# A change to a kernel

A Trainium2 kernel in raw Bass. Each change is traced through the code before it is run; then its result is given, and at the end why.

## The inputs

From the reference program:

~~~python
D_MODEL = 1024
BATCH = 1
SEQ = 512
DEPTH = 2
N_MIXERS = 2
HEAD_DIM = 128
N_MAIN_HEADS = 12
N_MEM_HEADS = 4
N_MEM = 256
INNER = (N_MAIN_HEADS + N_MEM_HEADS) * HEAD_DIM
MAIN_W = N_MAIN_HEADS * HEAD_DIM
MEM_W = N_MEM_HEADS * HEAD_DIM
RET_KEY_DIM = HEAD_DIM // 2
BLOCK_Q = 128
RET_CHUNK = 128
ROPE_BASE = 10000.0
EPS = 1e-6
NEG = -1e30
FOX_IN = 3 * MAIN_W + N_MAIN_HEADS + MEM_W + INNER
RET_IN = 2 * N_MAIN_HEADS * RET_KEY_DIM + MAIN_W + MEM_W + INNER
N_FOX = len(range(0, DEPTH, N_MIXERS))
N_RET = len(range(1, DEPTH, N_MIXERS))
DEPTH_2 = 1
DILATED_PATTERNS = ((128, 1), (512, 4), (2048, 16))
N_GROUPS = len(DILATED_PATTERNS)
HEADS_PER_GROUP = 4
N_HEADS_A = N_GROUPS * HEADS_PER_GROUP
QKV_WIDTH = N_HEADS_A * HEAD_DIM
ATTN_OUT = HEADS_PER_GROUP * HEAD_DIM
CONV_DIM = D_MODEL
CONV_WIDTH = 31
D_FF = 2816
FFN_CONV_WIDTH = 3
N_BUCKETS = 32
MAX_DISTANCE = 2048
IN_WIDTH = 3 * QKV_WIDTH + 2 * CONV_DIM + 2 * D_MODEL
RMS_EPS = 1e-6
LN_EPS = 1e-5
def setup_inputs(seed=0):
    out = dict(first_inputs(seed))
    for name, value in second_inputs(seed + 1).items():
        if name != "x":
            out[name + "_2"] = value
    return out
def setup_inputs(seed=0):
    import zlib
    import numpy as np
    out = dict(_drawn_inputs(seed))
    spreads = {}
    factors = {'mem_norm_g': 8.0, 'b_gate_2': 8.0, 'conv_ln_b_2': 3.381, 'ffn_conv_b_2': 3.38}
    for name, (base, spread) in spreads.items():
        noise = np.random.default_rng([zlib.crc32(name.encode()), seed]).standard_normal(out[name].shape)
        drawn = base * np.exp(spread * noise) if base else spread * noise
        out[name] = __import__('jax').numpy.asarray(drawn.astype(out[name].dtype))
    for name, factor in factors.items():
        out[name] = (out[name] * factor).astype(out[name].dtype)
    return out
~~~

## The kernel

This version passes the check below. Parts that the changes do not touch are left out, as marked.

~~~python
from contextlib import ExitStack
from typing import NamedTuple
import concourse.bass as bass
import numpy as np
from concourse import mybir
F32 = mybir.dt.float32
F32R = mybir.dt.float32r
BF16 = mybir.dt.bfloat16
ALU = mybir.AluOpType
ACT = mybir.ActivationFunctionType
AX = mybir.AxisListType.X
P = 128
S = 512
D = 1024
KC = D // P
NT = S // P
NMEM = 256
MT = NMEM // P
HEADS = 12
MEM_HEADS = 4
MAIN_W = HEADS * P
# ... lines 22 to 25 left out
DK = P // 2
# ... lines 27 to 32 left out
CONV = 31
FFC = 3
D_FF = 2816
FC = D_FF // P
# ... lines 37 to 48 left out
class Phase(NamedTuple):
# ... lines 50 to 58 left out
    def slot(self, par, b):
        return self.place(par, b) % RING
    def g(self, i, k):
        return i * self.ng + (self.G + k)
    def bank(self, k, i=0):
        return (i * self.ng + self.G + k) % 2
# ... lines 65 to 71 stand in the diff
        out[name] = Phase(B, G, nb, ng, HEADS if name == "fox" else 0)
        if name == "fox":
            out["val0"] = Phase(B + nb, G + ng, HEADS, 0)
            B += HEADS
        B += turns * nb
        G += turns * ng
# ... lines 78 to 83 stand in the diff
V_NORM, V_FINAL, V_MEM, V_BGATE, V_DWB, V_LNG, V_LNB = 0, 16, 24, 32, 48, 56, 64
V_MPRE, V_MPOST, V_FPRE, V_FPOST, V_ROWS = 72, 80, 88, 96, 104
V_FINALPRE, V_HALFGATE, V_COLS = 104, 112, 128
def build(nc, t, out):
    PH, TOTAL = phases()
    order = list(PH)
    ctx = ExitStack()
    with ctx:
        def sb(name, shape, dt=F32, scope=ctx):
            return scope.enter_context(nc.sbuf_tensor(name, shape, dt))
        def pb(name):
            return ctx.enter_context(nc.psum_tensor(name, [P, 512], F32))
        def sem(name):
            return ctx.enter_context(nc.semaphore(name))
        X = sb("X", [P, KC, S])
# ... lines 99 to 104 left out
        ident = sb("ident", [P, P])
        mean_d = sb("mean_d", [P, P])
        vec = sb("vec", [P, V_COLS])
        dwT = sb("dwT", [P, KC * CONV + 8])
        ffT = sb("ffT", [P, 4 * 2 * FC])
        rms = sb("rms", [P, S])
        acc = sb("acc", [P, S])
        sq = sb("sq", [P, S])
# ... lines 113 to 118 left out
        with ExitStack() as begin:
            xin = sb("xin", [P, NT, D], F32, begin)
            memin = sb("memin", [P, MT, D], F32, begin)
            dwrows = sb("dwrows", [CONV, D], F32, begin)
            ffrows = sb("ffrows", [2 * FC, 4, P], F32, begin)
# ... lines 124 to 130 stand in the diff
        with ExitStack() as one:
            with ExitStack() as kept:
                values = sb("values", [P, HEADS, S], F32, kept)
# ... lines 134 to 143 left out
            probs = sb("probs", [P, 1280], F32, one)
# ... lines 145 to 155 left out
        f_x, f_a, f_b, f_one = probs[0:HEADS, 0:S], probs[0:HEADS, S:2 * S], probsT[0:HEADS, 0:S], probsT[0:HEADS, S:2 * S]
# ... lines 157 to 200 left out
        proj = [pb(f"proj{i}") for i in range(2)]
        A = [pb(f"A{i}") for i in range(4)]
        PV = pb("PV")
        VT = pb("VT")
        piece = [*A, *proj, PV, VT]
        swapped = VT[:]
        x_bank = [*A, VT, PV, A[0], A[1]]
# ... lines 208 to 230 left out
        w_hi = sem("w_hi")
        w_lo = sem("w_lo")
        w_used = sem("w_used")
        evac = sem("evac")
        in_x = [sem(f"in_x{part}") for part in range(X_PARTS)]
        in_mem, in_vec, in_const = sem("in_mem"), sem("in_vec"), sem("in_const")
        in_rope, in_bucket, in_c, in_btab = sem("in_rope"), sem("in_bucket"), sem("in_c"), sem("in_btab")
        in_decay = [sem(f"in_decay{e}") for e in range(2)]
        act_turn, sp_turn, dve_turn = sem("act_turn"), sem("sp_turn"), sem("dve_turn")
# ... lines 240 to 245 stand in the diff
        b_made, b_out, o_last = sem("b_made"), sem("b_out"), sem("o_last")
        h_hi, h_ready = sem("h_hi"), sem("h_ready")
        sq_ready, sq2_ready, acc_done = sem("sq_ready"), sem("sq2_ready"), sem("acc_done")
        stats, rms_ready, sq2_scaled, sq2_summed = sem("stats"), sem("rms_ready"), sem("sq2_scaled"), sem("sq2_summed")
        f_step, f_act, c_ready = sem("f_step"), sem("f_act"), sem("c_ready")
# ... lines 251 to 257 left out
        v_summed, v_spread, v_rooted, v_kept = ([sem(x + str(L)) for L in range(2)] for x in ("v_summed", "v_spread", "v_rooted", "v_kept"))
# ... lines 259 to 268 left out
        x_squared, x_rooted, x_diag, x_spread = sem("x_squared"), sem("x_rooted"), sem("x_diag"), sem("x_spread")
        in_mask = sem("in_mask")
        sq_last, x_kept, x_added = sem("sq_last"), sem("x_kept"), sem("x_added")
        x_done, y_scaled, x_sq, x_sq_used = sem("x_done"), sem("y_scaled"), sem("x_sq"), sem("x_sq_used")
# ... lines 273 to 282 left out
            def mark(self, ins):
                ins.then_inc(self.s, 1)
                self.k += 1
            def settle(self):
                self.eng.wait_ge(self.s, self.base + self.k)
# ... lines 288 to 295 left out
        w_fox, w_ret, w_win = view(t["fox_w_in"][0]), view(t["ret_w_in"][0]), view(t["w_in_2"][0])
# ... lines 297 to 300 left out
        Z_FOX, QM_FOX = 3 * MAIN_W + HEADS + MEM_W, 3 * MAIN_W + HEADS
        V_RET, QM_RET, Z_RET = MAIN_W, 2 * MAIN_W, 2 * MAIN_W + MEM_W
# ... lines 303 to 310 stand in the diff
                L = int(name[-1])
                main, qm, zz = ((w_fox, QM_FOX, Z_FOX), (w_ret, QM_RET, Z_RET))[L]
                return ((main, i * P + qm, 0, 8), (w_kv[L], i * P, 0, 8), (w_kv[L], i * P + MEM_W, 0, 8),
                        (main, i * P + (zz + MAIN_W), 0, 8))[b]
            if name in ("wo0", "wo1"):
                return w_o[int(name[-1])], i * (2 * P) + (b % 2) * P, 8 * (b // 2), 8
            if name == "ret":
                return w_ret, i * P + b * HEADS * DK if b < 2 else i * (2 * P) + Z_RET + (b - 2) * P, 0, 8
            if name in ("val0", "val1"):
                w, col = ((w_fox, 2 * MAIN_W), (w_ret, V_RET))[int(name[-1])]
                return w, col + b // 4 * S, b % 4 * 2, 8
            if name == "glu":
                return w_win, i * P + (GLU0 + b * D), 0, 8
# ... lines 324 to 326 left out
            if name == "mix":
                return ((w_win, i * P + GATES0, 0, 8), (w_win, i * P + (GATES0 + D), 0, 8), (w_pw, i * P, 0, 8),
                        (w_ao, i * P, 0, 4))[b]
            if name == "out":
                return w_o2, i * (2 * P) + b * P, 0, 8
            if name == "up":
# ... lines 333 to 339 stand in the diff
            n = PH[name].n(i, b) + ahead
            if isinstance(n, int):
                of = next(x for x in reversed(order) if PH[x].B <= n)
# ... lines 343 to 352 left out
        def ret_place(e, j):
            bank, at = ((A[e], 0), (A[2 + e], 0), (PV, 2 * P * e), (A[2 + e], 3 * P))[j]
            return bank[:, at:at + S - j * P]
        ret_sum = (PV, A[0])
        others = (VT, PV, *proj)
# ... lines 358 to 364 left out
        def _(sp):
            def load(name, i, b, par=0):
                ph = PH[name]
                n, s = ph.n(i, b), ph.slot(par, b)
                w, col, row, rows = source(name, i, b)
                since(sp, w_used, n - (RING - 1))
                apart(sp, sp_turn)
                if name == "down":
                    sp.dma_start(wraw[s][:].rearrange("p c n -> p (c n)"), w[row * P:(row + 1) * P, :]).then_inc(w_landed[s], 16)
                elif name in ("val0", "val1"):
                    sp.dma_start(by_columns(wraw[s]), w[:, row:row + 2, col:col + S]).then_inc(w_landed[s], 16)
                else:
                    sp.dma_start(wraw[s][:, 0:rows, :], w[:, row:row + rows, bass.ds(col, P)]).then_inc(w_landed[s], 16)
            rows_by = lambda v, names="(a p) -> a p": v.rearrange(names, p=P)
            def load_x(part):
# ... lines 380 to 391 stand in the diff
                                 ("b_gate_2", V_BGATE, 16), ("conv_dw_b_2", V_DWB, 8), ("conv_ln_g_2", V_LNG, 8),
                                 ("conv_ln_b_2", V_LNB, 8), ("norm_mix_pre_2", V_MPRE, 8),
# ... lines 394 to 397 left out
                sp.dma_start(vrows[row:row + rows, :], rows_by(v)).then_inc(in_vec, 16)
            sp.dma_start(forget_b, t["fox_b_f"].rearrange("a h -> h a")).then_inc(in_vec, 16)
            sp.wait_ge(rb_set, 1)
            sp.dma_start(rb[0:BUCKETS, :], t["rel_bias_2"]).then_inc(in_bucket, 16)
            sp.dma_start(hot[:], t["c_bucket"]).then_inc(in_bucket, 16)
            sp.dma_start(dwrows[:], t["conv_dw_w_2"][0]).then_inc(in_bucket, 16)
            for c in range(FFC):
# ... lines 405 to 411 stand in the diff
                    for i in range(1, HEADS):
                        for b in range(3):
                            load(name, i, b, i)
                    continue
                if name == "val0":
                    continue
                if TURNS[name] == 1:
                    for b in range(PH[name].nb):
                        load(name, 0, b)
                    continue
                if name == "down":
                    for f in range(FC):
                        load(name, f // 2, f % 2, f // 2 % 2)
                        if f == 0:
                            sp.dma_start(gains[:], t["norm_ffn_post_2"][0:1, :].broadcast_to([P, D])).then_inc(in_gain, 16)
                    continue
                pars = pairs(name)
                with sp.Fori(0, TURNS[name] // pars) as h:
                    for par in range(pars):
                        for b in range(PH[name].nb):
                            load(name, h * pars + par, b, par)
            for x in range(2 * NT):
                i, h = divmod(x, 2)
                sp.wait_ge(o_dve, x + 1)
                sp.dma_start(out[0, i * P:(i + 1) * P, h * S:(h + 1) * S],
                             xtok[:, i, h * S:(h + 1) * S]).then_inc(stored, 16)
            sp.wait_ge(stored, 16 * 2 * NT)
        @block.gpsimd
        def _(pool):
            def split(name, i, b, par=0):
                ph = PH[name]
                n, s = ph.n(i, b) + LO_AHEAD, (ph.place(par, b) + LO_AHEAD) % RING
                if isinstance(n, int) and n >= TOTAL:
                    return
                r = rows_of(name, i, b, LO_AHEAD)
                pool.wait_ge(w_hi, n + 1)
                pool.tensor_tensor(wlo[s][:, 0:r, :], wraw[s][:, 0:r, :], whi[s][:, 0:r, :].bitcast(F32), ALU.subtract).then_inc(w_lo, 1)
            pool.memset(rb[:], 1.0).then_inc(rb_set, 1)
# ... lines 450 to 456 stand in the diff
                if i == 0:
                    split("fox", 0, 2)
                    for b in range(4):
                        split("val0", 0, b)
                    pool.wait_ge(b_out, 2)
                    pool.dma_start(b_dram, bias_rows[:]).then_inc(b_stored, 16)
# ... lines 463 to 471 left out
                pool.dma_start(cbias[:], row.broadcast_to([P, S])).then_inc(in_c, 16)
                if i:
                    split("fox", i, 2, i)
                else:
                    for b in range(4, HEADS):
                        split("val0", 0, b)
# ... lines 478 to 480 left out
                pool.tensor_tensor(cdiag[:].rearrange("p (a b) -> p a b", a=NT), cbias[:].rearrange("p (a b) -> p a b", a=NT),
                                   maskf.unsqueeze(1).broadcast_to([P, NT, P]), ALU.add).then_inc(c_masked, 1)
# ... lines 483 to 533 left out
            for c in range(1, KC):
                pool.wait_ge(x_sq, c + 1)
                if c == 1:
                    pool.tensor_tensor(acc[:], sq[:], sq2[:], ALU.add).then_inc(x_added, 1)
                else:
                    pool.wait_ge(x_added, c - 1)
                    pool.tensor_tensor(acc[:], acc[:], (sq, sq2)[c % 2][:], ALU.add).then_inc(x_added, 1)
# ... lines 541 to 552 left out
        def _(act):
            own = Own(act, act_own)
            f = act.activation
            def split(name, i, b, par=0):
                ph = PH[name]
                n, n0 = ph.n(i, b) + HI_AHEAD, ph.place(par, b) + HI_AHEAD
                if isinstance(n, int) and n >= TOTAL:
                    return
                s = n0 % RING
                act.wait_ge(w_landed[s], landed(ph, i, n0, par))
                r = rows_of(name, i, b, HI_AHEAD)
                since(act, w_used, n - (RING - 1))
                f(whi[s][:, 0:r, :], wraw[s][:, 0:r, :], ACT.Copy).then_inc(w_hi, 1)
# ... lines 566 to 574 left out
            def first_hi(n):
                act.wait_ge(w_landed[n], 16)
                f(whi[n][:], wraw[n][:], ACT.Copy).then_inc(w_hi, 1)
# ... lines 578 to 586 stand in the diff
            first_h(1)
            first_hi(0)
            first_h(2)
            first_h(3)
# ... lines 591 to 601 stand in the diff
                if i:
                    act.wait_ge(x_squared, i)
                f(memsq[:], xin[:, i, :], ACT.Square, accum_out=x_sums[:, i:i + 1]).then_inc(x_squared, 1)
            act.wait_ge(x_squared, NT)
# ... lines 606 to 611 stand in the diff
                if a:
                    act.wait_ge(mem_sq, a)
                f(memsq[:], memin[:, a, :], ACT.Square, accum_out=small[:, 20 + a:21 + a]).then_inc(mem_sq, 1)
            act.wait_ge(mem_sq, MT)
            own.mark(f(small[:, 22:24], small[:, 20:22], ACT.Ln, scale=1.0 / D, bias=EPS))
# ... lines 617 to 620 left out
            f(f_b, f_a, ACT.Exp).then_inc(f_act, 1)
            act.wait_ge(f_act, 1)
            f(f_a, f_b, ACT.Ln, bias=1.0).then_inc(f_act, 1)
            def mem_high(c):
                act.wait_ge(mem_turned, c + 1)
                f(Mh[:, c, :], A[c % 4][:, 0:NMEM], ACT.Identity, scale=vec[:, V_MEM + c:V_MEM + c + 1]).then_inc(mem_hi, 1)
# ... lines 627 to 641 left out
            def z_and_v(name, i, u):
# ... lines 643 to 647 left out
                f(vtok[0][:].rearrange("p a b -> p (a b)")[:, 0:NMEM], VT[:, 0:NMEM], ACT.Copy).then_inc(v_out, 1)
# ... lines 649 to 674 left out
            def ret_square(r, e):
# ... lines 676 to 679 left out
                f(r_high[e][:], osq[e][:], ACT.Copy).then_inc(r_ob, 1)
# ... lines 681 to 687 left out
            def ret_tanh(i, e):
                act.wait_ge(evac, PH["ret"].g(i, 2 + e) + 1)
# ... lines 690 to 698 left out
            def keep_values(L, group):
                for j in range(NT):
                    if j < NT - 1:
                        act.wait_ge(v_summed[L], (NT - 1) * group + j + 1)
                    else:
                        act.wait_ge(w_used, PH["val" + str(L)].n(0, 4 * group + 3) + 1)
                    f(kept_values(group, j), v_banks[L][group][j][:].rearrange("p (h n) -> p h n", h=4), ACT.Identity,
                      scale=(x_roots, v_roots)[L][:, j:j + 1]).then_inc(v_kept[L], 1)
# ... lines 707 to 733 left out
            def wo_step(name, i, kk):
                ph = PH[name]
                L = int(name[-1])
# ... lines 737 to 746 left out
                f(hc, xc, ACT.Identity, scale=col(V_NORM + 8 if L == 0 else V_FINALPRE)).then_inc(h_hi, 1)
                since(act, acc_done, c + KC * L)
                apart(act, act_turn)
                f(sq[:], xc, ACT.Square).then_inc(sq_ready, 1)
                if L == 1:
                    f(sq2[:], xc, ACT.Square, scale=col(V_FINAL)).then_inc(sq2_ready, 1)
# ... lines 753 to 764 left out
            act.wait_ge(taken0, 2)
# ... lines 766 to 795 left out
            f(rms1[:], VT[:], ACT.Exp, scale=-0.5).then_inc(rms_ready, 1)
# ... lines 797 to 829 left out
            def d_copy(h, x, bank):
                act.wait_ge(d_turned, 4 * h + x + 1)
                at, w = PART[x]
                f(dST[:, at:at + w], A[bank][:, 0:w], ACT.Copy).then_inc(d_out, 1)
            def d_result(h):
                act.wait_ge(d_pv, h + 1)
                f(Ah[:, h, :], PV[:], ACT.Copy).then_inc(d_hi, 1)
            def d_vtok(h, g):
                act.wait_ge(d_vturned, GROUPS * h + g + 1)
                f(dv[g][:].rearrange("p a b -> p (a b)"), VT[:], ACT.Copy).then_inc(d_v, 1)
            def layer_norm(b):
# ... lines 841 to 857 left out
                if 6 <= b < 10:
                    for c in (2 * b - 12, 2 * b - 11):
                        act.wait_ge(l_gated, c + 1)
                        f(Ch[:, c, :], C[:, c, :], ACT.Copy, scale=0.5).then_inc(l_hi, 1)
# ... lines 862 to 897 left out
            def mix_hi(i):
                act.wait_ge(m_mixed, i + 1)
                apart(act, act_turn)
                f(Gh[:, i, :] if isinstance(i, int) else Gh[:, bass.ds(i, 1), :].rearrange("p a n -> p (a n)"),
                  mixed[:], ACT.Copy, scale=0.5).then_inc(m_hi, 1)
# ... lines 903 to 923 left out
            def post_square(name, c, k, gi):
# ... lines 925 to 928 left out
                f(sq[:], yc_, ACT.Square).then_inc(sq_ready, 1)
# ... lines 930 to 936 left out
            f(sq2[:], proj[PH["out"].bank(1)][:], ACT.Square).then_inc(sq_last, 1)
            act.sem_inc(sq_ready, 1)
            rms_of(VT, VT, 4)
            def up_high(c):
                act.wait_ge(x_done, KC + c + 1)
                f(Hh[:, c, :], A[c % 4][:], ACT.Identity, scale=vec[:, V_FPRE + c:V_FPRE + c + 1]).then_inc(h_hi, 1)
            def up_keep(c):
                act.wait_ge(h_ready, 3 * KC + c + 1)
                if c > 1:
                    act.wait_ge(x_added, max(1, c - 2))
                f((sq, sq2)[c % 2][:], A[c % 4][:], ACT.Square).then_inc(x_sq, 1)
                f(X[:, c, :], A[c % 4][:], ACT.Copy).then_inc(x_kept, 1)
# ... lines 949 to 961 left out
            def up_last(i):
                act.wait_ge(u_f, i + 1)
                apart(act, act_turn)
                f(Fh[:, i, :] if isinstance(i, int) else Fh[:, bass.ds(i, 1), :].rearrange("p a n -> p (a n)"),
                  ff[:], ACT.Copy).then_inc(u_hi, 1)
            def keep_rows(k):
                act.wait_ge(o_turned, k + 1)
                f(xtok[:, k % NT, k // NT * S:(k // NT + 1) * S], VT[:], ACT.Copy).then_inc(o_act, 1)
# ... lines 970 to 994 left out
            for i in range(NT):
                for h in range(2):
                    act.wait_ge(y_done, 2 * i + h + 1)
                    since(act, y_squared, 2 * i + h - 1)
                    f((sq, sq2)[h][:], y_bank[i][h][:], ACT.Square, accum_out=y_sums[:, 2 * i + h:2 * i + h + 1]).then_inc(y_squared, 1)
                    if h == 0:
                        act.wait_ge(y_squared, 2 * i + 1)
                        own.mark(f(y_half[:, i:i + 1], y_sums[:, 2 * i:2 * i + 1], ACT.Identity, scale=1.0 / D, bias=EPS))
                act.wait_ge(y_squared, 2 * i + 2)
                own.settle()
                own.mark(f(y_logs[:, i:i + 1], y_sums[:, 2 * i + 1:2 * i + 2], ACT.Ln, scale=1.0 / D, bias=y_half[:, i:i + 1]))
# ... lines 1006 to 1008 left out
        def _(dve):
            own = Own(dve, dve_own)
            tt, ts, stt = dve.tensor_tensor, dve.tensor_scalar, dve.scalar_tensor_tensor
            def ch(x, c):
# ... lines 1013 to 1019 stand in the diff
            def take_x(c):
                dve.wait_ge(turned0, 2 + c)
                dve.tensor_copy(X[:, c, :], x_bank[c][:]).then_inc(x_done, 1)
            def first_low(c):
                dve.wait_ge(h_hi, c + 1)
                stt(Hl[:, c, :], x_bank[c][:], vec[:, V_NORM + c:V_NORM + c + 1], Hh[:, c, :].bitcast(F32),
                    ALU.mult, ALU.subtract).then_inc(h_ready, 1)
            dve.wait_ge(taken0, 1)
            for c in range(KC):
# ... lines 1029 to 1038 stand in the diff
            dve.wait_ge(x_spread, 1)
            ts(rms[:], A[3][:], float(D), None, ALU.mult).then_inc(rms_ready, 1)
            dve.wait_ge(rms_ready, 1)
# ... lines 1042 to 1049 stand in the diff
            own.settle()
            own.mark(ts(f_a, f_x, -1.0, None, ALU.mult))
            dve.memset(f_one, 1.0).then_inc(f_step, 1)
# ... lines 1053 to 1084 stand in the diff
            def softmax(u, widths, at):
                if widths is FOXW:
                    dve.wait_ge(c_masked, u + 1)
                for i in range(NT):
# ... lines 1089 to 1097 left out
                    else:
                        ins = dve.reduce_max(tops[:, i:i + 1], A[i][:, 0:widths[i]], AX)
# ... lines 1100 to 1104 left out
                ts(negmax, tops, -1.0, None, ALU.mult).then_inc(maxed, 1)
# ... lines 1106 to 1117 left out
            def head_out(u, head, last=False):
                dve.wait_ge(pv_done, u + 1)
                dve.wait_ge(gated, u + 1)
                stt(ob[0][:], PV[:], 0.5, gate[0][:], ALU.mult, ALU.mult).then_inc(o_done, 1)
# ... lines 1122 to 1129 left out
            def softmax_turn(name, i, u, before, head):
# ... lines 1131 to 1142 left out
                if name == "fox":
                    stt(q[:], proj[ph.bank(0, i)][:], SCALE, rms[:], ALU.mult, ALU.mult).then_inc(evac, 1)
                    arrived(name, i, 1)
                    tt(k[:], proj[ph.bank(1, i)][:], rms[:], ALU.mult).then_inc(evac, 1)
                    head_out(u - 1, head)
                    arrived(name, i, 2)
                    tt(z[0][:], proj[ph.bank(2, i)][:], rms[:], ALU.mult).then_inc(evac, 1)
                    return
                stt(qm, proj[ph.bank(0)][:], SCALE, rms[:], ALU.mult, ALU.mult).then_inc(evac, 1)
# ... lines 1152 to 1154 left out
                dve.tensor_copy(km, proj[ph.bank(1)][:, 0:NMEM]).then_inc(evac, 1)
                arrived(name, i, 2)
                dve.tensor_copy(vT[:, 0:NMEM], proj[ph.bank(2)][:, 0:NMEM]).then_inc(evac, 1)
# ... lines 1158 to 1160 left out
                tt(z[0][:], proj[ph.bank(3)][:], rms[:], ALU.mult).then_inc(evac, 1)
# ... lines 1162 to 1186 left out
            def rope(i, b, dst):
# ... lines 1188 to 1190 left out
                tt(dst[:], proj[ph.bank(b)][:], rcos[:], ALU.mult).then_inc(evac, 1)
# ... lines 1192 to 1195 left out
            def ret_turn(i):
# ... lines 1197 to 1207 left out
                tt(z[0][:], proj[ph.bank(2)][:], rms[:], ALU.mult).then_inc(evac, 1)
# ... lines 1209 to 1213 left out
                tt(z[1][:], proj[ph.bank(3)][:], rms[:], ALU.mult).then_inc(evac, 1)
            def wo_step(name, i, kk):
                ph = PH[name]
                L = int(name[-1])
# ... lines 1218 to 1223 left out
                tt(ch(X, c), ch(X, c), proj[ph.bank(kk)][:], ALU.add).then_inc(evac, 1)
                dve.wait_ge(h_hi, c + (KC * (L + 1) + 1))
                stt(ch(Hl, c), ch(X, c), col(V_NORM + 8 if L == 0 else V_FINALPRE), ch(Hh, c).bitcast(F32),
                    ALU.mult, ALU.subtract).then_inc(h_ready, 1)
                dve.wait_ge(sq_ready, c + (KC * L + 1))
# ... lines 1229 to 1235 left out
                if isinstance(c, int) and c == 0:
                    dve.tensor_copy(acc[:], sq[:]).then_inc(acc_done, 1)
                else:
                    dve.wait_ge(acc_done, c + KC * L)
                    tt(acc[:], acc[:], sq[:], ALU.add).then_inc(acc_done, 1)
# ... lines 1241 to 1262 left out
            dve.tensor_copy(mean_r[:], mean_d[:]).then_inc(v_rooted[1], 1)
            dve.wait_ge(v_spread[1], 1)
            ts(v_roots, VT[:, 0:NT], float(D // P), None, ALU.mult).then_inc(v_rooted[1], 1)
# ... lines 1266 to 1282 left out
            tt(rms[:], rms[:], A[0][:], ALU.mult).then_inc(sq2_scaled, 1)
# ... lines 1284 to 1308 left out
            for c in range(KC):
# ... lines 1310 to 1312 left out
                tt(cval, banks[0][:], rms[:], ALU.mult).then_inc(evac, 1)
# ... lines 1314 to 1316 left out
                tt(cgate, banks[1][:], rms[:], ALU.mult).then_inc(evac, 1)
# ... lines 1318 to 1321 left out
                stt(cin[:, c, CONV - 1:], ctanh, 1.0, cval, ALU.add, ALU.mult).then_inc(g_in, 1)
                dve.wait_ge(g_in, c + 1)
            def d_soft(h, lay):
# ... lines 1325 to 1334 left out
                ts(d_neg[:, 4 * lay:4 * lay + 4], dstat[:, 16 * lay:16 * lay + 4], -1.0, None, ALU.mult).then_inc(d_maxed, 1)
# ... lines 1336 to 1355 left out
            def d_result(h):
                dve.wait_ge(d_hi, h + 1)
                tt(Al[:, h, :], PV[:], Ah[:, h, :].bitcast(F32), ALU.subtract).then_inc(d_lo, 1)
# ... lines 1359 to 1413 left out
            def mix_gate(i, b):
                arrived("mix", i, b)
                tt(mg[:], proj[PH["mix"].bank(b)][:], rms[:], ALU.mult).then_inc(evac, 1)
# ... lines 1417 to 1419 left out
            def mix_conv(i):
                arrived("mix", i, 2)
                dve.wait_ge(m_tanh, i * 2 + 2)
                stt(yc[:], tc[:], 1.0, proj[PH["mix"].bank(2)][:], ALU.add, ALU.mult).then_inc(evac, 1)
            def mix_sum(i):
                arrived("mix", i, 3)
                stt(ya[:], ta[:], 1.0, proj[PH["mix"].bank(3)][:], ALU.add, ALU.mult).then_inc(evac, 1)
# ... lines 1427 to 1451 left out
            def add_square(k):
                dve.wait_ge(sq_ready, k)
                dve.wait_ge(acc_done, k - 1)
                tt(acc[:], acc[:], sq[:], ALU.add).then_inc(acc_done, 1)
# ... lines 1456 to 1458 left out
            for c in range(KC):
# ... lines 1460 to 1463 left out
                dve.tensor_copy(Y[:, c, :], proj[PH["out"].bank(b)][:]).then_inc(evac, 1)
# ... lines 1465 to 1467 left out
            def up_scale(c):
                since(dve, x_kept, c - 3)
                stt(A[c % 4][:], Y[:, c, :], vec[:, V_MPOST + c:V_MPOST + c + 1], VT[:], ALU.mult, ALU.mult).then_inc(y_scaled, 1)
            def up_add(c):
                dve.wait_ge(y_scaled, c + 1)
                tt(A[c % 4][:], X[:, c, :], A[c % 4][:], ALU.add).then_inc(x_done, 1)
            def up_low(c):
                dve.wait_ge(h_hi, 3 * KC + c + 1)
                stt(Hl[:, c, :], A[c % 4][:], vec[:, V_FPRE + c:V_FPRE + c + 1], Hh[:, c, :].bitcast(F32),
                    ALU.mult, ALU.subtract).then_inc(h_ready, 1)
# ... lines 1478 to 1498 left out
            def up_turn(i, before, par):
# ... lines 1500 to 1502 left out
                for b, src in enumerate((ug, uv)):
                    arrived("up", i, b)
                    bank = (PV, A[3])[b] if first else proj[ph.bank(b)]
                    tt(src[:, FFC - 1:FFC - 1 + S], bank[:], rms[:], ALU.mult).then_inc(evac, 1)
# ... lines 1507 to 1546 left out
        def _(pe):
            mm = pe.matmul
            def products(name, i, b, kk, acts, n=S, first=True, last=True, chunks=KC, each=None, par=0, bank=None, free=None):
                ph = PH[name]
                s = ph.slot(par, b)
                if first:
                    since(pe, evac, ph.g(i, kk) - 1 if free is None else free)
                pe.wait_ge(w_lo, ph.n(i, b) + 1)
                dst = (bank or proj[ph.bank(kk, i if name == "fox" else 0)])[:, 0:n]
                ah, al, base = acts
                for c in range(chunks):
                    if each:
                        each(c)
                    xh, xl = ah[:, base + c, 0:n], al[:, base + c, 0:n]
                    mm(dst, whi[s][:, c, :], xh, start=(first and c == 0), stop=False)
                    mm(dst, whi[s][:, c, :], xl, start=False, stop=False)
                    ins = mm(dst, wlo[s][:, c, :], xh, start=False, stop=(last and c == chunks - 1))
# ... lines 1564 to 1569 stand in the diff
                pe.wait_ge(in_x[c * X_PARTS // KC], 16)
                if c == 5:
                    pe.wait_ge(taken0, 1)
                if c > 5:
                    pe.wait_ge(x_done, c - 5)
# ... lines 1575 to 1582 stand in the diff
                mm(bank, whi[at][:, c, :], Hl[:, c, :], start=False, stop=False)
            def low_part(bank, at, c):
                ins = mm(bank, wlo[at][:, c, :], Hh[:, c, :], start=False, stop=(c == KC - 1))
                if c == KC - 1:
                    ins.then_inc(w_used, 1)
# ... lines 1588 to 1619 stand in the diff
            for x in range(2):
                mm((VT, A[1])[x][0:HEADS, 0:448], rb[:], hot[:, x * 448:(x + 1) * 448], start=True, stop=True).then_inc(b_made, 1)
            for c in range(KC):
                pe.transpose(PV[:, c * CONV:(c + 1) * CONV], dwrows[:, c * P:(c + 1) * P], ident[0:CONV, 0:CONV])
            for c in range(4):
                ins = pe.transpose(PV[:, 256 + c * 2 * FC:256 + (c + 1) * 2 * FC], ffrows[:, c, :], ident[0:2 * FC, 0:2 * FC])
            ins.then_inc(turned0, 1)
            def turn_mem(c):
# ... lines 1628 to 1633 stand in the diff
                since(pe, probs_out, u)
                for i in range(NT):
                    w = P * (i + 1)
# ... lines 1637 to 1643 left out
            def turn_probs(u, kind):
                pe.wait_ge(normed, u + 1)
                if kind == "fox":
                    for j in range(NT):
                        for i in range(j, NT):
                            ins = pe.transpose(A[j][:, (i - j) * P:(i - j + 1) * P],
                                               probs[:, FOXAT[i] + j * P:FOXAT[i] + (j + 1) * P], ident[:])
                else:
                    for j in range(MT):
                        for i in range(NT):
                            ins = pe.transpose(A[j][:, i * P:(i + 1) * P],
                                               probs[:, NMEM * i + j * P:NMEM * i + (j + 1) * P], ident[:])
# ... lines 1656 to 1738 left out
            def wo_turn(name, i, u):
# ... lines 1740 to 1750 left out
                for b in range(2):
                    products(name, i, 2 + b, b, (Oh, Ol, KC), first=False, each=last_head if u and b == 0 else None)
            def statistics(k, bank=VT, source=acc):
                pe.wait_ge(acc_done, k)
                mm(bank[:], mean_d[:], source[:], start=True, stop=True).then_inc(stats, 1)
            def values_of(L, b, ready=0):
                ph = PH["val" + str(L)]
                s, banks = ph.slot(0, b), v_banks[L][b // 4]
                pe.wait_ge(w_lo, ph.n(0, b) + 1)
                high, low = by_columns(whi[s]), by_columns(wlo[s])
                parts = [(c, j) for c in range(2) for j in range(NT)]
                if b % 4 == 3:
                    parts = [(c, j) for j in range(NT) for c in range(2)]
                for c, j in parts:
# ... lines 1765 to 1771 stand in the diff
                    ins = mm(y, Hh[:, x, at], low[:, c, :], start=False, stop=(x == KC - 1))
# ... lines 1773 to 1779 stand in the diff
                if b == 4:
                    pe.wait_ge(mem_lo, KC)
# ... lines 1782 to 1797 left out
            softmax_turn("mem0", 0, HEADS, "fox")
            with pe.Fori(1, MEM_HEADS) as i:
                softmax_turn("mem0", i, i + HEADS, "mem")
# ... lines 1801 to 1803 left out
            pe.wait_ge(v_out, MEM_HEADS)
            pe.wait_ge(probs_out, HEADS + MEM_HEADS)
            pe.wait_ge(o_done, HEADS + MEM_HEADS)
            for b in range(HEADS):
                if b == 4:
                    pe.wait_ge(evac, PH["ret"].g(0, 0))
# ... lines 1810 to 1831 left out
            pe.wait_ge(v_out, 2 * MEM_HEADS)
            pe.wait_ge(probs_out, HEADS + 2 * MEM_HEADS)
            pe.wait_ge(o_done, HEADS + 2 * MEM_HEADS)
            products("glu", 0, 0, 0, H, each=lambda c: pe.wait_ge(h_ready, 2 * KC + c + 1))
# ... lines 1836 to 1877 left out
            def d_weigh_residues(h, half):
                pe.wait_ge(d_out, 4 * h + 3 + half)
# ... lines 1880 to 1893 left out
            for h in range(JOINED):
                for b in range(9):
# ... lines 1896 to 1918 left out
                    if h == JOINED - 1 and b == 2:
                        pe.wait_ge(c_summed, KC - 1)
                        mm(A[3][:], mean_d[:], c_sum[:], start=True, stop=True).then_inc(l_mean, 1)
                    if h == JOINED - 1 and b == 5:
                        pe.wait_ge(c_sq_summed, KC - 1)
                        mm(A[3][:], mean_d[:], c_sq_sum[:], start=True, stop=True).then_inc(l_var, 1)
# ... lines 1925 to 1946 left out
            pe.wait_ge(w_lo, ob2.n(0, 1) + 1)
# ... lines 1948 to 1968 left out
            mm(VT[:], mean_d[:], sq2[:], start=False, stop=True).then_inc(stats, 1)
# ... lines 1970 to 1972 left out
            pe.wait_ge(w_lo, up.n(1, 0) + 1)
            for c in range(KC):
                pe.wait_ge(h_ready, 3 * KC + c + 1)
# ... lines 1976 to 1982 left out
            pe.wait_ge(w_lo, up.n(1, 1) + 1)
            pe.wait_ge(x_kept, KC)
            for c in range(KC):
                if c == 4:
                    pe.wait_ge(x_added, KC - 1)
                    mm(VT[:], mean_d[:], acc[:], start=True, stop=True).then_inc(x_sq_used, 1)
# ... lines 1989 to 2016 left out
            def down_ready(f):
                pe.wait_ge(u_lo, f + 1)
                pe.wait_ge(w_lo, dn.n(f // 2, f % 2) + 1)
# ... lines 2020 to 2056 left out
def tables():
# ... lines 2058 to 2060 left out
    half = DK // 2
# ... lines 2062 to 2098 left out
~~~

## The check

Each version is built for the chip and then run in the instruction-level simulator with its race detector on. The run must end, and the outputs must be finite and agree with the reference within bounds. A version can fail by a data race, a semaphore race, a deadlock, NaN or inf, wrong values, a read of memory that it has not written, or a refusal by the build. The simulator fills memory that was never written with NaN and refuses most reads of bytes that still belong to an earlier tile.

## Change 1, to the kernel above

~~~diff
--- before.py
+++ after.py
@@ -65,7 +65,7 @@
 def phases():
     out, B, G = {}, 0, 0
     for name, turns, nb, ng in (
-        ("forget", 1, 1, 1), ("fox", HEADS, 3, 3), ("mem0", MEM_HEADS, 4, 4), ("wo0", KC // 2, 4, 2),
+        ("fox", HEADS, 3, 3), ("mem0", MEM_HEADS, 4, 4), ("wo0", KC // 2, 4, 2),
         ("val1", 1, HEADS, 0), ("ret", HEADS // 2, 4, 4), ("mem1", MEM_HEADS, 4, 4), ("wo1", KC // 2, 4, 2),
         ("glu", KC, 2, 2), ("dil", 1, 9 * JOINED, 9 * JOINED), ("mix", KC, 4, 4),
         ("out", KC // 2, 2, 2), ("up", FC, 2, 2), ("down", FC // 2, 2, 0)):
@@ -78,6 +78,8 @@
     return out, B
 X_DVE = 6
 X_PARTS = 4
+COLS = 32
+WARM = 10
 DIL_BLOCKS = ((0, 0), (0, 1), (1, 0), (1, 1), (2, 0), (2, 1), (0, 2), (1, 2), (2, 2))
 CHUNK_SUMS = (0, 5, 10, 15, 21, 26, 29)
 SQUARE_SUMS = {30: (1, 2, 3), 31: (4, 5), 32: (6, 7)}
@@ -124,7 +126,9 @@
             sb("filler0", [P, 512], F32, begin)
             memsq = sb("memsq", [P, D], F32, begin)
             vrows = sb("vrows", [V_ROWS, P], F32, begin)
-            sb("filler1", [P, 2944], F32, begin)
+            forget_w = sb("forget_w", [P, KC, COLS], F32, begin)
+            forget_sum = sb("forget_sum", [P, COLS], F32, begin)
+            sb("filler1", [P, 2944 - (KC + 1) * COLS], F32, begin)
             rb = sb("rb", [BUCKETS + 1, HEADS + 4], F32, begin)[:, 0:HEADS]
             hot = sb("hot", [BUCKETS + 1, HOT_ALL], F32, begin)
             bias_rows = sb("bias_rows", [HEADS, HOT_ALL], F32, begin)
@@ -240,6 +244,8 @@
         c_stored, b_stored, c_masked = sem("c_stored"), sem("b_stored"), sem("c_masked")
         dve_own, act_own = sem("dve_own"), sem("act_own")
         rb_set = sem("rb_set")
+        in_forget, warm_set, f_parts, f_kept, f_summed = (sem(x) for x in (
+            "in_forget", "warm_set", "f_parts", "f_kept", "f_summed"))
         turned0 = sem("turned0")
         taken0 = sem("taken0")
         mem_sq, mem_rms, mem_scaled, mem_turned, mem_hi, mem_lo = (sem(x) for x in ("mem_sq", "mem_rms", "mem_scaled", "mem_turned", "mem_hi", "mem_lo"))
@@ -303,8 +309,6 @@
         QKV = GROUPS * JOINED * P
         GLU0, GATES0 = 3 * QKV, 3 * QKV + 2 * D
         def source(name, i, b):
-            if name == "forget":
-                return w_fox, 3 * MAIN_W, 0, 8
             if name == "fox":
                 return w_fox, i * P + [0, MAIN_W, Z_FOX][b], 0, 8
             if name in ("mem0", "mem1"):
@@ -333,7 +337,7 @@
                 return w_up, i * P + b * D_FF, 0, 8
             if name == "down":
                 return w_dn, 0, i * 2 + b, 8
-        TURNS = {"forget": 1, "fox": HEADS, "val0": 1, "mem0": MEM_HEADS, "wo0": KC // 2, "val1": 1, "ret": HEADS // 2,
+        TURNS = {"fox": HEADS, "val0": 1, "mem0": MEM_HEADS, "wo0": KC // 2, "val1": 1, "ret": HEADS // 2,
                  "mem1": MEM_HEADS, "wo1": KC // 2, "glu": KC, "dil": 1, "mix": KC, "out": KC // 2,
                  "up": FC, "down": FC // 2}
         def rows_of(name, i, b, ahead):
@@ -380,12 +384,12 @@
                 at = slice(part * (D // X_PARTS), (part + 1) * (D // X_PARTS))
                 sp.dma_start(xin[:, :, at], rows_by(t["x"][0], "(a p) n -> p a n")[:, :, at]).then_inc(in_x[part], 16)
             load_x(0)
-            load("forget", 0, 0)
+            load("fox", 0, 0)
             load_x(1)
-            load("fox", 0, 0)
+            load("fox", 0, 1)
             load_x(2)
             load_x(3)
-            load("fox", 0, 1)
+            sp.dma_start(forget_w[:], w_fox[:, :, 3 * MAIN_W:3 * MAIN_W + COLS]).then_inc(in_forget, 16)
             load("fox", 0, 2)
             sp.dma_start(memin[:], rows_by(t["mem"][0], "(a p) n -> p a n")).then_inc(in_mem, 16)
             for x, row, rows in (("final_norm_g", V_FINAL, 8), ("mem_norm_g", V_MEM, 8),
@@ -405,7 +409,7 @@
                 sp.dma_start(ffrows[:, c, :], rows_by(t["ffn_conv_w_2"][0, c])).then_inc(in_bucket, 16)
             sp.dma_start(ffrows[:, 3, :], rows_by(t["ffn_conv_b_2"][0])).then_inc(in_bucket, 16)
             sp.dma_start(maskf, t["c_mask"]).then_inc(in_mask, 16)
-            for name in order[1:]:
+            for name in order:
                 if name == "fox":
                     for b in range(HEADS):
                         load("val0", 0, b)
@@ -450,7 +454,6 @@
             for n in range(LO_AHEAD):
                 pool.wait_ge(w_hi, n + 1)
                 pool.tensor_tensor(wlo[n][:], wraw[n][:], whi[n][:].bitcast(F32), ALU.subtract).then_inc(w_lo, 1)
-            split("forget", 0, 0)
             def fox_turn(i):
                 split("fox", i, 0, i)
                 split("fox", i, 1, i)
@@ -578,9 +581,9 @@
             def first_h(c):
                 act.wait_ge(turned0, 2 + c)
                 f(Hh[:, c, :], x_bank[c][:], ACT.Identity, scale=vec[:, V_NORM + c:V_NORM + c + 1]).then_inc(h_hi, 1)
-            act.dma_start(ident[:], t["c_ident"]).then_inc(in_const, 16)
             act.dma_start(vrows[V_NORM:V_NORM + 16, :],
                           t["norm_g"].rearrange("a n -> (a n)").rearrange("(a p) -> a p", p=P)).then_inc(in_const, 16)
+            act.dma_start(ident[:], t["c_ident"]).then_inc(in_const, 16)
             logs()
             act.wait_ge(taken0, 1)
             first_h(0)
@@ -591,11 +594,6 @@
             first_hi(1)
             for c in range(4, KC):
                 first_h(c)
-            first_hi(2)
-            for c in range(X_DVE, KC):
-                act.wait_ge(h_ready, c + 1)
-                f(X[:, c, :], x_bank[c][:], ACT.Copy).then_inc(x_done, 1)
-            split("forget", 0, 0)
             for part in range(X_PARTS):
                 act.wait_ge(in_x[part], 16)
             for i in range(NT):
@@ -606,6 +604,7 @@
             own.mark(f(x_logs, x_sums, ACT.Ln, scale=1.0 / D, bias=EPS))
             own.settle()
             f(x_roots, x_logs, ACT.Exp, scale=-0.5).then_inc(x_rooted, 1)
+            first_hi(2)
             split("fox", 0, 0)
             act.wait_ge(in_mem, 16)
             for a in range(MT):
@@ -1013,7 +1012,7 @@
                 return x[:, c, :] if isinstance(c, int) else x[:, bass.ds(c, 1), :].rearrange("p a n -> p (a n)")
             def arrived(name, i, b):
                 dve.wait_ge(w_used, PH[name].n(i, b) + 1)
-            dve.memset(mean_d[:], 1.0 / D)
+            dve.memset(mean_d[:], 1.0 / D).then_inc(warm_set, 1)
             dve.memset(tops8, -3e38)
             dve.wait_ge(turned0, 1)
             dve.tensor_copy(vec[:, 0:16], PV[:, 0:16]).then_inc(taken0, 1)
@@ -1029,10 +1028,11 @@
                 first_low(c)
                 if c < 2:
                     take_x(c)
-            for c in range(2, X_DVE):
+            for c in range(2, KC):
                 take_x(c)
-            arrived("forget", 0, 0)
-            dve.tensor_copy(f_x, proj[PH["forget"].bank(0)][0:HEADS, :]).then_inc(evac, 1)
+            dve.wait_ge(in_forget, 16)
+            tt(forget_w[:], forget_w[:], vec[:, V_NORM:V_NORM + KC].unsqueeze(2).broadcast_to([P, KC, COLS]), ALU.mult)
+            own.mark(dve.reduce_sum(forget_sum[:], ident[:].rearrange("p (a c) -> p c a", c=COLS), AX))
             dve.wait_ge(x_rooted, 1)
             tt(sq[:].rearrange("p (a b) -> p a b", a=NT), ident[:].unsqueeze(1).broadcast_to([P, NT, P]),
                x_roots.unsqueeze(2).broadcast_to([P, NT, P]), ALU.mult).then_inc(x_diag, 1)
@@ -1042,8 +1042,20 @@
             fox = PH["fox"]
             arrived("fox", 0, 0)
             stt(q[:], proj[fox.bank(0)][:], SCALE, rms[:], ALU.mult, ALU.mult).then_inc(evac, 1)
-            dve.wait_ge(evac, 1)
-            own.mark(tt(f_x, f_x, rms[0:HEADS, :], ALU.mult))
+            arrived("fox", 0, 1)
+            tt(k[:], proj[fox.bank(1)][:], rms[:], ALU.mult).then_inc(evac, 1)
+            dve.wait_ge(f_parts, 1)
+            dve.tensor_copy(acc[:], A[0][:]).then_inc(f_kept, 1)
+            dve.wait_ge(turned0, 2 + KC)
+            own.mark(dve.tensor_copy(vec[:, 16:V_ROWS], A[2][:, 16:V_ROWS]))
+            for x in range(2):
+                dve.wait_ge(b_made, x + 1)
+                dve.tensor_copy(bias_rows[:, x * 448:(x + 1) * 448], (VT, A[1])[x][0:HEADS, 0:448]).then_inc(b_out, 1)
+            dve.wait_ge(turned0, 3 + KC)
+            ts(dwT[:, 0:KC * CONV], PV[:, 0:KC * CONV], 0.5, None, ALU.mult)
+            dve.tensor_copy(ffT[:], PV[:, 256:256 + 8 * FC]).then_inc(taken0, 1)
+            dve.wait_ge(f_summed, 1)
+            own.mark(tt(f_x, A[0][0:HEADS, :], rms[0:HEADS, :], ALU.mult))
             own.settle()
             dve.wait_ge(in_vec, 16 * 11)
             own.mark(ts(f_x, f_x, forget_b, None, ALU.add))
@@ -1053,32 +1065,21 @@
             own.settle()
             tt(f_a, f_a, f_x, ALU.min).then_inc(f_step, 1)
             own.mark(ts(f_x, f_x, 0.0, None, ALU.min))
+            arrived("fox", 0, 2)
+            tt(z[0][:], proj[fox.bank(2)][:], rms[:], ALU.mult).then_inc(evac, 1)
             dve.wait_ge(mem_rms, 1)
             for a in range(MT):
                 ts(memin[:, a, :], memin[:, a, :], small[:, 24 + a:25 + a], None, ALU.mult).then_inc(mem_scaled, 1)
-            arrived("fox", 0, 1)
-            tt(k[:], proj[fox.bank(1)][:], rms[:], ALU.mult).then_inc(evac, 1)
-            dve.wait_ge(turned0, 2 + KC)
-            own.mark(dve.tensor_copy(vec[:, 16:V_ROWS], A[2][:, 16:V_ROWS]))
-            own.settle()
-            tt(vec[:, V_FINALPRE:V_FINALPRE + 8], vec[:, V_FINAL:V_FINAL + 8], vec[:, V_MPRE:V_MPRE + 8], ALU.mult)
-            ts(vec[:, V_HALFGATE:V_HALFGATE + 16], vec[:, V_BGATE:V_BGATE + 16], 0.5, None, ALU.mult).then_inc(taken0, 1)
-            for x in range(2):
-                dve.wait_ge(b_made, x + 1)
-                dve.tensor_copy(bias_rows[:, x * 448:(x + 1) * 448], (VT, A[1])[x][0:HEADS, 0:448]).then_inc(b_out, 1)
-            dve.wait_ge(turned0, 3 + KC)
-            ts(dwT[:, 0:KC * CONV], PV[:, 0:KC * CONV], 0.5, None, ALU.mult)
-            dve.tensor_copy(ffT[:], PV[:, 256:256 + 8 * FC]).then_inc(taken0, 1)
             dve.wait_ge(f_act, 2)
             tt(f_a, f_a, f_x, ALU.subtract).then_inc(f_step, 1)
             dve.wait_ge(f_step, 3)
             dve.tensor_tensor_scan(f_b, f_one, f_a, 0.0, ALU.mult, ALU.add).then_inc(c_ready, 1)
+            tt(vec[:, V_FINALPRE:V_FINALPRE + 8], vec[:, V_FINAL:V_FINAL + 8], vec[:, V_MPRE:V_MPRE + 8], ALU.mult)
+            ts(vec[:, V_HALFGATE:V_HALFGATE + 16], vec[:, V_BGATE:V_BGATE + 16], 0.5, None, ALU.mult).then_inc(taken0, 1)
             def mem_low(c):
                 dve.wait_ge(mem_hi, c + 1)
                 stt(Ml[:, c, :], A[c % 4][:, 0:NMEM], vec[:, V_MEM + c:V_MEM + c + 1], Mh[:, c, :].bitcast(F32),
                     ALU.mult, ALU.subtract).then_inc(mem_lo, 1)
-            arrived("fox", 0, 2)
-            tt(z[0][:], proj[fox.bank(2)][:], rms[:], ALU.mult).then_inc(evac, 1)
             dve.wait_ge(taken0, 2)
             for c in range(KC):
                 mem_low(c)
@@ -1564,6 +1565,9 @@
                 ins.then_inc(w_used, 1)
             H = (Hh, Hl, 0)
             M = (Mh, Ml, 0)
+            pe.wait_ge(warm_set, 1)
+            for _ in range(WARM):
+                mm(PV[:, 0:P], mean_d[:], mean_d[:], start=True, stop=True)
             pe.wait_ge(in_const, 32)
             pe.transpose(PV[:, 0:16], vrows[0:16, :], ident[0:16, 0:16]).then_inc(turned0, 1)
             def turn_x(c):
@@ -1575,8 +1579,8 @@
                 for i in range(NT):
                     ins = pe.transpose(x_bank[c][:, i * P:(i + 1) * P], xin[:, i, c * P:(c + 1) * P], ident[:])
                 ins.then_inc(turned0, 1)
-            to_forget, to_q = proj[PH["forget"].bank(0)][:], proj[PH["fox"].bank(0)][:]
-            s_forget, s_q = PH["forget"].slot(0, 0), PH["fox"].slot(0, 0)
+            to_q, to_k = proj[PH["fox"].bank(0)][:], proj[PH["fox"].bank(1)][:]
+            s_q, s_k = PH["fox"].slot(0, 0), PH["fox"].slot(0, 1)
             def high_parts(bank, at, c):
                 pe.wait_ge(h_ready, c + 1)
                 mm(bank, whi[at][:, c, :], Hh[:, c, :], start=(c == 0), stop=False)
@@ -1588,32 +1592,33 @@
             for c in range(4):
                 turn_x(c)
             pe.wait_ge(w_hi, 1)
-            high_parts(to_forget, s_forget, 0)
-            high_parts(to_forget, s_forget, 1)
+            for c in range(4):
+                high_parts(to_q, s_q, c)
             turn_x(4)
             turn_x(5)
-            high_parts(to_forget, s_forget, 2)
-            high_parts(to_forget, s_forget, 3)
+            pe.wait_ge(w_hi, 2)
+            for c in range(4):
+                high_parts(to_k, s_k, c)
+            pe.wait_ge(w_lo, 1)
+            for c in range(4):
+                low_part(to_q, s_q, c)
             turn_x(6)
             turn_x(7)
-            pe.wait_ge(w_hi, 2)
-            for c in range(4):
+            for c in range(4, KC):
                 high_parts(to_q, s_q, c)
-            pe.wait_ge(w_lo, 1)
-            for c in range(4):
-                low_part(to_forget, s_forget, c)
-            for c in range(4, KC):
-                high_parts(to_forget, s_forget, c)
-                low_part(to_forget, s_forget, c)
-                high_parts(to_q, s_q, c)
+                low_part(to_q, s_q, c)
+                high_parts(to_k, s_k, c)
             pe.wait_ge(w_lo, 2)
             for c in range(KC):
-                low_part(to_q, s_q, c)
-            def spread_roots(c):
-                if c == 3:
-                    pe.wait_ge(x_diag, 1)
-                    mm(A[3][:], mean_d[:], sq[:], start=True, stop=True).then_inc(x_spread, 1)
-            products("fox", 0, 1, 1, H, each=spread_roots)
+                low_part(to_k, s_k, c)
+            pe.wait_ge(x_diag, 1)
+            mm(A[3][:], mean_d[:], sq[:], start=True, stop=True).then_inc(x_spread, 1)
+            pe.wait_ge(x_done, KC)
+            for half in range(2):
+                for part in range(4):
+                    c = 4 * half + part
+                    ins = mm(A[0][COLS * part:COLS * (part + 1), :], forget_w[:, c, :], X[:, c, :], start=(half == 0), stop=(half == 1))
+            ins.then_inc(f_parts, 1)
             pe.wait_ge(in_vec, 16 * 11)
             pe.transpose(A[2][:, 0:V_ROWS], vrows[:], ident[0:V_ROWS, 0:V_ROWS]).then_inc(turned0, 1)
             pe.wait_ge(in_bucket, 16 * 7)
@@ -1628,6 +1633,8 @@
                 for a in range(MT):
                     ins = pe.transpose(A[c % 4][:, a * P:(a + 1) * P], memin[:, a, c * P:(c + 1) * P], ident[:])
                 ins.then_inc(mem_turned, 1)
+            pe.wait_ge(f_kept, 1)
+            mm(A[0][0:COLS, :], forget_sum[:], acc[:], start=True, stop=True).then_inc(f_summed, 1)
             products("fox", 0, 2, 2, H)
             def fox_scores(u):
                 pe.wait_ge(evac, PH["fox"].g(u, 1) + 1)
@@ -1765,7 +1772,7 @@
                     x, y, at = b % 4 * 2 + c, banks[j][:], slice(j * P, (j + 1) * P)
                     if ready and j == 0:
                         pe.wait_ge(h_ready, ready + x + 1)
-                    if L == 0 and (x, j) == (0, NT - 1):
+                    if L == 0 and (x, j) == (0, 2 + PH["fox"].bank(2)):
                         pe.wait_ge(evac, PH["fox"].g(0, 2) + 1)
                     mm(y, Hh[:, x, at], high[:, c, :], start=(x == 0), stop=False)
                     mm(y, Hl[:, x, at], high[:, c, :], start=False, stop=False)
@@ -1773,7 +1780,7 @@
                     if x == KC - 1 and j < NT - 1:
                         ins.then_inc(v_summed[L], 1)
                 ins.then_inc(w_used, 1)
-            pe.wait_ge(taken0, 3)
+            pe.wait_ge(taken0, 2)
             pe.wait_ge(b_out, 2)
             pe.wait_ge(evac, PH["fox"].g(0, 1) + 1)
             for b in range(HEADS):
~~~

### Trace

1. The hunks in order.
   - `phases`: "forget" goes, so every B and G drops by 1.
   - New constants `COLS = 32`, `WARM = 10`.
   - SBUF: `forget_w` [128,8,32] and `forget_sum` [128,32] are carved out of `filler1`.
   - Five new semaphores; `source` and `TURNS` lose forget.
   - SP: fox block loads move earlier, a `forget_w` DMA is added, and the loop runs over `order`.
   - Pool: `split("forget")` is removed.
   - Activation: the two const DMAs swap, the X copies for c = 6, 7 go, `first_hi(2)` moves.
   - Vector: memset increments `warm_set`; X copies cover all c; forget math, k, vec and bias work is reordered; `taken0` now ends after the vec products.
   - Tensor: warm matmuls, q/k products, column-tiled forget matmuls, a summing matmul, and changed waits in `values_of` and before the heads.

2. Space. `forget_w` takes 8·32 = 256 floats and `forget_sum` 32, together 288 = (8+1)·32. The filler becomes 2944−288 = 2656, so the sum is unchanged and later addresses hold.

3. Phase numbers. Fox now has B=0, G=0, nb=3; val0 sits between. The loads go fox 0, 1, 2 in order, n = 0, 1, 2, slots 0, 1, 2. Formerly forget=0, fox=1, 2, 3, so three preloaded blocks replace four. `first_hi(0)`, `first_hi(1)`, `first_hi(2)` make n = 0..2. Then Act `split("fox",0,0)` produces n = HI_AHEAD. Formerly `first_hi(0..2)` then `split("forget")` made n=HI_AHEAD and `split("fox",0,0)` made the next, so HI_AHEAD = 3, consistent with the new sequence starting at 3. Pool: `for n in range(LO_AHEAD)` then the former `split("forget")` gave n=LO_AHEAD; now `split("fox",0,0)` gives it. Both stay contiguous.

4. Does the SP loop over `order` skip or repeat anything? `order[0]` is now "fox", and that branch loads val0 and then fox i ≥ 1. The former `order[1:]` began with fox as well.

5. Bank parity: `bank(k,i) = (i*ng+G+k)%2`. With G=0, q uses proj[0], k proj[1], z proj[0]. `products("fox",0,2,2,H)` waits `since(evac, g(0,2)-1)` = 1, the q evacuation, which frees proj[0]. For q and k no prior reader exists in proj. Later phases use `ph.bank`, which adapts. Vector's evac order is q (1), k (2), z (3); g = 0, 1, 2. Removing the forget evac leaves the numbering aligned.

6. `values_of` changes the wait to `(x, j) == (0, 2 + bank(2))` = (0, 2). Bank list `piece = [*A, *proj, PV, VT]` is printed but `v_banks` is left out. Formerly bank(2) with G=1 was (1+2)%2 = 1, and j = 3 was used, so 2+bank equals 3 then and 2 now. So group banks at j=2,3 are proj[0], proj[1], and z now in proj[0] is guarded at j=2. What of j=3, proj[1], the k result? The wait `evac >= g(0,1)+1` = 2 precedes the heads. Good.

7. Const DMAs. Tensor waits `in_const` 32, both DMAs, so the swap is harmless. Warm matmuls read `mean_d` after `warm_set` 1, which follows the memset. They write PV[:,0:128]; the PV transpose follows on the same queue, and PE writes land in issue order per the Trainium skill's PSUM page. Vector reads PV after `turned0` 1. No other PV access is earlier. `mean_d` is fp32, as is its statistics use.

8. X banks: x_bank = A0..A3, VT, PV, A0, A1. `turn_x(c)` for c=5 waits `taken0` 1; for c=6 waits `x_done` 1 (c=0), and c=7 `x_done` 2. But Act's `first_h` and Vector's `first_low` also read those banks. On Vector, `first_low(c)` precedes `take_x(c)`, and `first_low` waits `h_hi` c+1, posted by Act's completed read. `x_done` c+1 then covers both, as Vector runs in order. For c in 2..7, `take_x` follows all `first_low`. Semaphore `x_done` now has one incrementing engine, reaching 8; `up_high` waits `KC + c + 1`, unchanged since totals match.

9. Is there a deadlock among early steps? Tensor: turn 0..3, `w_hi` 1, high q for 0..3 waiting `h_ready` c+1. Act issues `first_h(0)`, `first_h(1)`, `first_hi(0)`, then `first_h(2)`, `first_h(3)`. Of the turns, `h_ready` 4 needs only those of banks 0..3. Then turn 4, 5; `turn_x(5)` needs `taken0` 1, done. `w_hi` 2 comes from `first_hi(1)`, placed after `first_h(3)`; then `first_h(4..7)`. High k, then `w_lo` 1 from Pool after `w_hi` 1. Turn 6, 7 need `x_done` 1 and 2, available after `first_low(1)`. Then `h_ready` 5..8. `w_lo` 2 needs only `w_hi` 2. No cycle.

10. The x_sums path: Act squares xin, roots, `x_rooted`. Vector's `forget_w` multiply waits `in_forget` 16, reads `vec[:,0:8]`, written by an earlier `tensor_copy` followed by `dve.wait_ge(taken0, 1)`. Then `reduce_sum` into `forget_sum` reads ident; the Vector engine has seen ident only through `in_const`→`turned0`, which is transitive. ident viewed "p (a c) -> p c a", c=32, sums four blocks: forget_sum[p,c] = 1 when p%32 = c. Correct.
   The Tensor reads `forget_w` after `x_done` KC and `x_diag` (1), before `f_parts`. The multiply carries no increment; is its completion ordered? `own.mark(reduce_sum)` and `x_diag` are later Vector completions; x_diag's increment fires on completion of an instruction after it on the in-order queue, so it covers the multiply. The same idiom is used for `memset(tops8)`, and for `ts(dwT…)` before `copy(ffT).then_inc(taken0)`. `forget_sum` precedes `x_diag` likewise.

11. DMA `w_fox[:, :, 1536·3 : +32]`: FOX_IN is 4608+12+512+2048, so 32 columns are in range; columns 12..31 belong to qm and are finite. Runs of 128 B are legal. `view` is used elsewhere as [p, chunk, col]. Dtype: `forget_w` is F32; `w_fox` may be viewed F32 since it fills `wraw`, which is subtracted as F32. X is F32. Fp32 matmul operands match.

12. Forget matmuls write A[0][32·part : 32·(part+1), :], column tiles with M=32 at starts 0, 32, 64, 96. Order: half 0 for parts 0..3 with start, then half 1. Per the Trainium skill's PSUM page, zero regions are bank × quadrant, so the four groups are independent. K=128, one row tile, so different column tiles may share a bank. Is A[0] free? Last held x_bank[6]; `x_done` 8 covers its readers: Vector copy, `first_low` and Act `first_h`. Good. A[3] for `x_spread`: x_bank[3] needs its readers finished; before that Tensor waits only `x_diag`, which follows all `take_x` on Vector. Good.

13. A[0] afterwards: Vector copies to `acc` at `f_parts`, raises `f_kept`. `turn_mem(0)`, writing A[0] for c=0, must wait. The printed code places the `f_summed` matmul after the turn_mem definition and before z; lines 1628 to 1633 print only its tail, and the calls come later among left-out or following lines. The `f_summed` write follows `f_kept`. Vector then reads A[0][0:12] for f_x. `turn_mem(0)` must wait for that read; its condition is on `mem_scaled`. Vector raises `mem_scaled` only after f_x, and z, so `mem_scaled` waits cover it. Is `turn_mem` reached after z in order? Definition precedes z products; a wait on `mem_scaled` follows by data need, since it transposes memin.

14. Vector order vs Tensor order. Tensor: q, k, spread, f_parts, vec transpose to A[2], bias matmuls VT and A[1], PV transposes, then `f_kept`, sum, z. Vector: rms, q, k, `f_parts`, copy, vec, bias, dwT, `f_summed`, f_x, then forget chain, z, mem. No cycle. A[2] held x_bank[2], A[1] x_bank[7], VT x_bank[4], PV x_bank[5]: all covered by `x_done` 8.

15. `acc` and `sq` reuse: `sq` holds the diag and is read by the spread matmul; `acc` by the sum. The later first user of acc, in wo0, is far behind. `f_x` sits on `probs`, no overlap with begin scope shown, as before.

16. `taken0` now counts: 1 vec0, 2 after dwT/ffT, 3 after HALFGATE. Vector waits `taken0` 2 before `mem_low`, and Tensor waits 2 for PV/A[2] release. Act waits `taken0` 2 before `mem_high`, which reads `vec[:, V_MEM…]`. vec 16..104 was copied before dwT in order, so 2 covers it; A[2] was read then too. The later readers of V_FINALPRE and HALFGATE, in wo1 and the mix, come after many Vector completions. FINALPRE reads vec[16..] much later than its `own.mark` copy, and `own.settle()` follows. The count `k` includes the reduce mark, so settles remain consistent.

17. The f_x chain: `own.mark(tt(f_x, A[0], rms))`, `own.settle()`, add `forget_b`. A[0] is the sum over partitions of `forget_sum`·`acc`: the four chunk groups, normalised by g via vec and by rms. Values agree. `in_vec` 16·11 is awaited; the `vrows` transpose used it as well. `f_step` counts are unchanged. `f_act` 1 for Act reads the same.

18. Act order: removed `h_ready` waits and X copies; Act next waits in_x, squares. `first_hi(2)` moves past `x_rooted`; z and `w_lo` 3 need it, and nothing earlier does. Pool's `split("fox", 0, 0)` blocks there, harmlessly. Act's `logs()` remains. Does f_a on Act wait for f_step? Unprinted lines are unchanged.

19. Forecast: the riskiest new access is the column-tiled group in A[0] with its two reuses, closed by `x_done` KC, `f_kept`, `f_summed` and the later `mem_scaled`. Remaining doubt lies in left-out lines and in `forget_w`'s unmarked in-order completion; a pass is expected.

Verdict before the run: it passes the check (chance of passing: 69 in 100).

### Result

The version failed with a data race.

~~~text
RaceCondition: Single-core race (core 0)
READ(probs) without proper synchronization with prior op WRITE(probs) which is DVE instruction #37, but this READ is only synchronized with DVE instructions through #36.
Prior Instruction I-3725 : DVE TensorScalarPtr out=[dt.float32@probs_set:[[1280, 12], [1, 512]]] in=[dt.float32@probs_set:[[1280, 12], [1, 512]], 0] op0=AluOpType.min reverse0=False op1=AluOpType.bypass reverse1=False apply_transpose=False is_tensor_scalar_addr=False is_scalar_tensor_tensor=False is_tensor_tensor_scan=False negate_second_output=False  update:S[dve_own]++1
Current Instruction I-3732 : DVE TensorTensor wait:S[f_act]>=2 out=[dt.float32@probs_set+512:[[1280, 12], [1, 512]]] in=[dt.float32@probs_set+512:[[1280, 12], [1, 512]], dt.float32@probs_set:[[1280, 12], [1, 512]]] op=AluOpType.subtract  update:S[f_step]++1
~~~

## Trying a fix

Vector instruction #37, I-3725, is `own.mark(ts(f_x, f_x, 0.0, None, ALU.min))`; it writes the 12 by 512 view `f_x` of `probs` and raises `dve_own`. I-3732 is `tt(f_a, f_a, f_x, ALU.subtract)`, which reads that view after `f_act` 2 only. That wait likely reaches back through Activation's wait for the preceding `min` into `f_a`, #36, so #37 stays uncovered. Before the change, the `own.settle()` after the `vec[:, 16:V_ROWS]` copy covered this mark too. The change moved the copy ahead of the forget chain and deleted that settle. The vec products are still covered, because the settles of the forget chain follow the copy. The repair has to await #37 before the subtraction; directly in front of it, `z[0]` and the `memin` scaling need not wait.

~~~diff
--- before.py
+++ after.py
@@ -1072,4 +1072,5 @@
                 ts(memin[:, a, :], memin[:, a, :], small[:, 24 + a:25 + a], None, ALU.mult).then_inc(mem_scaled, 1)
             dve.wait_ge(f_act, 2)
+            own.settle()
             tt(f_a, f_a, f_x, ALU.subtract).then_inc(f_step, 1)
             dve.wait_ge(f_step, 3)
~~~

The settle waits for every Vector mark so far, including #37, so the subtraction is ordered after the write it reads. All those marks precede it on the same queue, so no deadlock arises, and no semaphore count or address changes. The remaining risk is a second fault hidden by this stop, in the reused `A` banks, the column-tiled forget sum or the `values_of` wait. The printed orders there hold, which favours a pass. Chance of passing: 85 in 100.

The patched version passed the check.

The run confirms that the missing wait on `dve_own` was the fault, and the check found no second one behind it; the patched version was not run on a chip. For the check the patch cures the fault with a real wait. It keeps every move of the change and gives up only that one wait's freedom. Directly after the minimum would also do. How `f_act` reaches back rests on left-out Activation lines, a guess marked as likely.

## Why change 1 failed

By the checker's rule, program order alone does not order a Vector read after a Vector write. The Trainium skill's VectorE page likewise asks for a semaphore, but it measured one intervening Vector op as enough to remove the staleness. Here the `z` product and two `memin` scalings intervene.

On a chip. Only the checker objects to this; by the code and the pages no harm to the result on a chip follows (not run).

The trace in hindsight. Step 17 walked the `f_x` chain, quoted its first product and `own.settle()`, then ended with "`f_step` counts are unchanged" and a remark on `f_act` 1. It never reached the last mark, the minimum with 0.0, or its reader, the subtract.

Step 16 had concluded from the mark count that "settles remain consistent". A consistent count says only that each settle waits for the right total. It does not say that a settle stands between each write and its reader.

Step 1 recorded the Vector hunk as "reordered" and did not list the deleted `own.settle()`, so no step asked what that wait had covered. The printed diff shows it as a removed line directly under the moved `vec` copy.

Step 19 called the A[0] group the riskiest access and put the remaining doubt on left-out lines and on `forget_w`. The patched version keeps that unmarked multiply unchanged and passes.

To carry over. When a change deletes a cumulative same-engine wait such as `own.settle()`, list the instructions of that engine after the last mark of the settle before it, up to the last mark that the deleted one awaited, whether they carry a mark or not. For each later access that depends on one of them, find the wait that still covers it. The deleted wait may guard more than the write beside it.
